# A change to a kernel

A Trainium2 kernel in Tile. Each change is traced through the code before it is run; then its result is given, and at the end why.

## The inputs

From the reference program:

~~~python
D_MODEL = 1024
BATCH = 1
SEQ = 256
DEPTH = 2
D_CONV = D_MODEL // 2
CONV_WIDTH = 31
D_SSM = D_MODEL // 2
SSM_GROUP = 16
N_SSM_GROUPS = D_SSM // SSM_GROUP
SSM_STATE = 64
N_DIR = 2
DT_MIN = 1e-3
DT_MAX = 1e-1
D_IN = 2 * D_CONV + D_SSM + 2 * D_MODEL
D_FF = ((8 * D_MODEL // 3 + 127) // 128) * 128
N_EXPERTS = 8
TOP_K = 2
N_DENSE = (DEPTH + 1) // 2
N_MOE = DEPTH // 2
RMS_EPS = 1e-6
LN_EPS = 1e-5
kernel_name = "hybrid_conv_s5_moe_encoder"
~~~

The reference program's inputs, by name, type and shape:

~~~text
x: float32 [1, 256, 1024]
norm_mix_g: float32 [2, 1024]
w_in: float32 [2, 1024, 3584]
conv_dw_w: float32 [2, 31, 512]
conv_dw_b: float32 [2, 512]
conv_ln_g: float32 [2, 512]
conv_ln_b: float32 [2, 512]
w_conv_proj: float32 [2, 512, 1024]
ssm_a_re: float32 [2, 2, 32, 64]
ssm_a_im: float32 [2, 2, 32, 64]
ssm_log_dt: float32 [2, 2, 32]
ssm_b_re: float32 [2, 32, 64, 16]
ssm_b_im: float32 [2, 32, 64, 16]
ssm_c_re: float32 [2, 2, 32, 16, 64]
ssm_c_im: float32 [2, 2, 32, 16, 64]
ssm_d: float32 [2, 512]
ssm_w_glu: float32 [2, 512, 512]
ssm_b_glu: float32 [2, 512]
w_ssm_proj: float32 [2, 512, 1024]
w_out: float32 [2, 1024, 1024]
norm_ffn_g: float32 [2, 1024]
ffn_w_gate: float32 [1, 1024, 2816]
ffn_w_up: float32 [1, 1024, 2816]
ffn_w_down: float32 [1, 2816, 1024]
router_w: float32 [1, 1024, 8]
router_b: float32 [1, 8]
moe_w_gate: float32 [1, 8, 1024, 2816]
moe_w_up: float32 [1, 8, 1024, 2816]
moe_w_down: float32 [1, 8, 2816, 1024]
final_norm_g: float32 [1024]
~~~

## The kernel

This version passes the check below. Parts that the changes do not touch are left out, as marked.

~~~python
# ... lines 1 to 5 stand in the diff
from concourse import mybir
F32 = mybir.dt.float32
F32R = mybir.dt.float32r
I32 = mybir.dt.int32
U32 = mybir.dt.uint32
AF = mybir.ActivationFunctionType
ALU = mybir.AluOpType
PSUM = bass.MemoryType.PSUM
DRAM = bass.MemoryType.DRAM
T = 256
D = 1024
DC = 512
DIN = 3584
DFF = 2816
NE = 8
NG = 32
CW = 31
CAP = 128
NB = DFF // 256
# ... lines 25 to 30 stand in the diff
def _cols():
    c, n = {}, 0
    for name, k in (("gmix", 8), ("gffn", 8), ("dwb", 4), ("lng", 4),
                    ("lnb", 4), ("bglu", 4), ("dskip", 4)):
        for l in range(2):
            c[name, l] = (n, k)
            n += k
    for name, k in (("gfin", 8), ("rw", 64), ("rb", 8), ("are", 64), ("aim", 64), ("ldt", 64)):
# ... lines 39 to 41 left out
COLS, NPAR = _cols()
class Body:
# ... lines 44 to 47 left out
    def dump(self, name, ap):
        if name in self.dbg:
            self.nc.gpsimd.dma_start(self.dbg[name], ap)
# ... lines 51 to 55 left out
    def mul(self, out, a, b):
        return self.tt(out, a, b, ALU.mult)
    def add(self, out, a, b):
        return self.tt(out, a, b, ALU.add)
    def sub(self, out, a, b):
        return self.tt(out, a, b, ALU.subtract)
    def stt(self, out, a, s, b, op0, op1):
        return self.nc.vector.scalar_tensor_tensor(out, a, s, b, op0=op0, op1=op1)
    def split(self, raw, n):
        h = self.hlp.tile([128, n], F32R, name="wh")
        lo = self.hlp.tile([128, n], F32R, name="wl")
# ... lines 67 to 70 left out
        raw = self.rawp.tile([128, 1024], F32, name="raw")
        self.nc.sync.dma_start(raw, w)
        return raw.rearrange("p (k f) -> p k f", k=nk)
    def unit(self, w, nk):
        raw = self.raw_unit(w, nk).rearrange("p k f -> p (k f)")
        return tuple(t.rearrange("p (k f) -> p k f", k=nk) for t in self.split(raw, 1024))
    def mm(self, out, l, r, start, stop, **kw):
        return self.nc.tensor.matmul(out, l, r, start=start, stop=stop, **kw)
# ... lines 79 to 82 left out
    def tr(self, out, in_):
        return self.nc.tensor.transpose(out, in_, self.ident)
# ... lines 85 to 91 left out
        for _ in range(3):
# ... lines 93 to 95 left out
    def bcast_tok(self, rs, name, bufs=1):
        ps = self.misc()
        for b in range(2):
            self.tr(ps[:, b * 128:(b + 1) * 128], rs[:, b:b + 1].to_broadcast([128, 128]))
        out = self.smallp.tile([128, T], F32, name=name, bufs=bufs)
        self.nc.scalar.copy(out, ps[:, :T])
        return out
    def misc(self):
        return self.psm.tile([128, 512], F32, name="misc")
    def mix(self):
        return self.psx.tile([128, 512], F32, name="mix")
    def acc(self):
        return self.psa.tile([128, 512], F32, name="acc")
    def h4(self, name, shape, dt=F32):
        return self.h4p.tile(shape, dt, name=name, tag="h4")
    def tb(self, name, shape, dt=F32):
        return self.tbp.tile(shape, dt, name=name, tag="tb")
    def tw(self, name, shape, dt=F32):
        return self.twp.tile(shape, dt, name=name, tag="tb")
    def t2(self, name, shape, dt=F32):
        return self.t2p.tile(shape, dt, name=name, tag="t2")
    def c2(self, name, shape, dt=F32):
        return self.c2p.tile(shape, dt, name=name, tag="c2")
    def slot(self, name, shape, dt=F32):
        return self.sp.tile(shape, dt, name=name, tag="slot")
    def tok_sum(self, tiles):
# ... lines 122 to 134 stand in the diff
        hh = self.hp.tile([128, 8, T], F32R, name="hh")
        hl = self.hp.tile([128, 8, T], F32R, name="hl")
        for k in range(8):
            nc.scalar.activation(hh[:, k], x[:, k], AF.Copy, scale=g[:, k:k + 1])
            self.stt(hl[:, k], x[:, k], g[:, k:k + 1], hh[:, k].bitcast(F32), ALU.mult, ALU.subtract)
        return (hh, hl) + self.rms_stat()
    def sq_sum(self):
        tiles = []
        for i in range(4):
            sq = self.c2("sq", [128, 2, T])
            self.nc.scalar.activation(sq, self.x[:, 2 * i:2 * i + 2], AF.Square)
            tiles += [sq[:, 0], sq[:, 1]]
        return self.tok_sum(tiles)
    def rms_of(self, ss):
        v = self.smallp.tile([128, 2], F32, name="rms_v")
        self.nc.vector.tensor_scalar(v, ss, 1.0 / D, 1e-6, op0=ALU.mult, op1=ALU.add)
        rs = self.smallp.tile([128, 2], F32, name="rms_s")
        self.rsqrt(rs, v, 2)
        return rs
    def rms_stat(self):
        rs = self.rms_of(self.sq_sum())
        return rs, self.bcast_tok(rs, "rstdb", 2)
    def consts(self):
        nc, cp = self.nc, self.cp
# ... lines 159 to 161 left out
        xs = self.a["xt"].rearrange("(k p) t -> p k t", p=128)
# ... lines 163 to 166 left out
        self.ident = cp.tile([128, 128], F32, name="ident")
        nc.vector.tensor_scalar(self.ident, ji, 0, None, op0=ALU.is_equal)
        self.ones = cp.tile([128, 1], F32, name="ones")
        nc.vector.memset(self.ones, 1.0)
        self.bgh = cp.tile([128, 8], F32, name="bgh")
        n0, k0 = COLS["bglu", 0]
        nc.vector.tensor_scalar(self.bgh, self.par[:, n0:n0 + 8], 0.5, None, op0=ALU.mult)
    def ssm_powers(self):
        nc = self.nc
        buf = self.tb("buf", [128, 1024])
        n = [0]
        def t(name, w=64):
            n[0] += w
            return buf[:, n[0] - w:n[0]]
        are, aim, ldt = self.col("are"), self.col("aim"), self.col("ldt")
        dt, mag, ang, k, r, ab, sn, cs = (t(n) for n in ("dt", "mag", "ang", "kk", "rr", "ab", "sn", "cs"))
# ... lines 183 to 188 stand in the diff
        nc.vector.tensor_scalar(k, k, -magic, None, op0=ALU.add)
        c1 = 6.28125
        c2 = float(np.float32(int((2 * math.pi - c1) * 2 ** 21) / 2 ** 21))
        c3 = 2 * math.pi - c1 - c2
        self.stt(r, k, -c1, ang, ALU.mult, ALU.add)
        self.stt(r, k, -c2, r, ALU.mult, ALU.add)
        self.stt(r, k, -c3, r, ALU.mult, ALU.add)
        lim = 3.1415925
        nc.vector.tensor_scalar(r, r, lim, -lim, op0=ALU.min, op1=ALU.max)
        self.stt(ab, r, -1.0, r, ALU.mult, ALU.max)
        nc.vector.tensor_scalar(ab, ab, -1.0, math.pi / 2, op0=ALU.mult, op1=ALU.add)
        nc.scalar.activation(sn, r, AF.Sin)
        nc.scalar.activation(cs, ab, AF.Sin)
        pw = self.setp2.tile([128, 2, 9, 2, NG], F32, name="pw")
# ... lines 203 to 221 left out
    def ssm_q(self):
        nc = self.nc
        are, aim = self.col("are"), self.col("aim")
        buf = self.tb("bufq", [128, 5, 64])
        a1r, a1i = self.pw[:, :, 1, 0], self.pw[:, :, 1, 1]
        def v(x):
            return x.rearrange("p (l g) -> p l g", l=2)
        q = self.setp2.tile([128, 2, 2, NG], F32, name="q")
        self.q = q
        nre, den, d2, t1, t2 = (buf[:, i] for i in range(5))
        nc.vector.tensor_scalar(v(nre), a1r, -1.0, None, op0=ALU.add)
        self.mul(den, are, are)
        self.mul(d2, aim, aim)
        self.add(den, den, d2)
        nc.vector.reciprocal(den, den)
        self.mul(t1, nre, are)
        self.mul(v(t2), a1i, v(aim))
        self.add(t1, t1, t2)
        self.mul(q[:, :, 0], v(t1), v(den))
        self.mul(v(t1), a1i, v(are))
# ... lines 242 to 252 stand in the diff
                    ps = slice(64 * h, 64 * h + 64)
                    src = pw[ps, :, plane, :].rearrange("p m g -> p g m")[:, :, (m0, m1)[h]]
                    if sign < 0:
                        nc.scalar.mul(tab[ps, i, :, j], src, -1.0)
                    else:
                        nc.scalar.copy(tab[ps, i, :, j], src)
        return tab
    def table(self, out, g0, ca, cb, tab, op):
        gs = slice(g0, g0 + 4)
# ... lines 262 to 264 left out
        def cc(x):
            return x[:, gs][:, :, None, :].to_broadcast([128, 4, 16, 16])
        def pp(i):
            return tab[:, i, gs].rearrange("p g r m -> p g (r m)")[:, :, :, None].to_broadcast([128, 4, 16, 16])
        self.mul(big(out), cc(ca), pp(0))
        self.mul(big(tmp), cc(cb), pp(1))
        self.tt(out, out, tmp, op)
    def load_b(self, l):
        b = self.tb("b", [128, 2, NG, 16])
        self.nc.scalar.dma_start(b, self.a["bc"][l, 0].rearrange("p (v g c) -> p v g c", v=2, g=NG))
        return b
    def ssm_prep_in(self, l):
        nc = self.nc
        pw = self.pw[:, l]
        a8 = self.ap.tile([128, 2, 2, NG], F32, name="a8", bufs=2)
        for i in range(2):
# ... lines 281 to 294 stand in the diff
                g, r = divmod(4 * j + k, 2)
# ... lines 296 to 306 stand in the diff
        qr = self.q[:, l, 0][:, :, None].to_broadcast([128, NG, 16])
        qi = self.q[:, l, 1][:, :, None].to_broadcast([128, NG, 16])
        self.mul(c1, c[:, 1], qi)
        self.mul(cp[:, 0], c[:, 0], qr)
        self.sub(cp[:, 0], cp[:, 0], c1)
        c1 = self.t2("c1", [128, NG, 16])
        self.mul(c1, c[:, 1], qr)
        self.mul(cn, c[:, 0], qi)
        self.add(cp[:, 1], cn, c1)
        cm = self.t2("cm", [128, NG, 16])
        nc.scalar.mul(cm, cp[:, 1], -1.0)
        gd = [self.dp.tile([15, 16, 4, 2, 16], F32, name=f"gd{l}_{q}") for q in range(4)]
        return (cp, cm), pt, gd
    def half_t(self, cp, pt, g0):
# ... lines 321 to 330 stand in the diff
        bd = self.t2("bd", [128, 8, 2, 2, 16])
        gs = slice(8 * q, 8 * q + 8)
        nc.gpsimd.memset(bd, 0.0)
        for h in range(2):
            ps = slice(64 * h, 64 * h + 64)
            for r in range(2):
                nc.gpsimd.tensor_copy(bd[ps, :, r, h], b[ps, r, gs])
        ps = self.misc()
        for s in range(2):
            for p in range(4):
                g = 4 * s + p
                for r in range(2):
                    self.mm(ps[32 * p:32 * p + 32, s * 128:(s + 1) * 128],
                            bd[:, g, r].rearrange("p h c -> p (h c)"), tq[s][:, p, r], r == 0, r == 1)
        for s in range(2):
            for p in range(4):
                g = 4 * s + p
                for r in range(2):
                    self.mm(ps[32 * p:32 * p + 16, 256 + s * 16:256 + (s + 1) * 16],
                            b[:, r, 8 * q + g], (cp[:, 0, 8 * q + g], cm[:, 8 * q + g])[r], r == 0, r == 1)
        gsb = self.t2("gsb", [128, 9, 2, 16])
        nc.scalar.copy(gsb[:, 1:9].rearrange("p m s c -> p s m c"),
                       ps[:, :256].rearrange("p (s m c) -> p s m c", s=2, m=8))
        for p in range(4):
            nc.scalar.copy(gsb[32 * p:32 * p + 16, 0].rearrange("p s c -> p (s c)"),
                           ps[32 * p:32 * p + 16, 256:288])
        for p in range(4):
            for eng, m0, n, r0, g0 in ((nc.gpsimd, 7, 8, 0, 0), (nc.scalar, 0, 7, 16, 2)):
                eng.dma_start(gd[m0:m0 + n, :, p].rearrange("m c s d -> c m (s d)"),
                              gsb[32 * p + r0:32 * p + r0 + 16, g0:g0 + n].rearrange("c m s d -> c m (s d)"))
    def load_w3(self, gd):
        w = self.tb("w", [128, 8, 4, 2, 16])
# ... lines 363 to 411 stand in the diff
        ev = eb.rearrange("p k r g -> p r g k")
# ... lines 413 to 437 stand in the diff
        self.nc.scalar.activation(h, v, AF.Copy, scale=scale)
        if scale == 1.0:
            self.sub(lo, v, h.bitcast(F32))
        else:
            self.stt(lo, v, scale, h.bitcast(F32), ALU.mult, ALU.subtract)
        return h, lo
    def dense(self, ps, wh, wl, ah, al, n, f):
# ... lines 445 to 599 stand in the diff
        hs = [self.gtp.tile([128, 4, HSW], F32, name="hs", tag="gate") for _ in range(2)]
        dv = d.rearrange("(j i c) t -> c j i t", j=2, i=4)
        for j in range(2):
# ... lines 603 to 628 stand in the diff
        tiles = []
        for i in range(2):
            s = slice(2 * i, 2 * i + 2)
            self.stt(cv[:, s], ps[:, None, :T].to_broadcast([128, 2, T]), -1.0 / DC, cv[:, s], ALU.mult, ALU.add)
# ... lines 633 to 650 stand in the diff
        yield
        dw, dt = [], []
        for q in range(4):
            d = []
            for i in range(2):
                d.append(self.put_by(f"dw{q}_{i}", self.half_w1(b, pb, 8 * q + 4 * i)))
                yield
            dw.append(d)
        cp, pt, gd = self.ssm_prep_out(1)
        yield
        for q in range(4):
            tq = []
# ... lines 663 to 673 left out
    def fetch(self, ds):
        out = []
        for d in ds:
            t = self.tb("ft", [128, 4, 2, 128])
            self.nc.sync.dma_start(t.rearrange("p g r m -> p (g r m)"), d)
            out.append(t)
        return out
    def ffn(self):
        nc = self.nc
        hh, hl, rs, rb = self.rms(self.col("gffn", 0))
        rb2 = rb[:, None, :].to_broadcast([128, 2, T])
        dn = self.psx.tile([128, 8, T], F32, name="dn")
        park = self.park()
        def first(b):
            pss = []
            for w in ("f_gate", "f_up"):
                ps = self.acc()
                for f in range(2):
                    wh, wl = self.unit(self.a[w][2 * b + f], 8)
# ... lines 693 to 695 left out
            g, up = gu[:, 0], gu[:, 1]
# ... lines 697 to 701 left out
            ah, al = aa[:, 0], aa[:, 1]
# ... lines 703 to 705 left out
        def second(b, ah, al):
            for k in range(2):
                wh, wl = self.unit(self.a["f_down"][2 * b + k], 1)
                for d in range(8):
                    s = slice(d * 128, d * 128 + 128)
                    self.mm3(dn[:, d], wh[:, 0, s], wl[:, 0, s], ah[:, k], al[:, k],
                             b == 0 and k == 0 and d % 2 == 0, b == NB - 1 and k == 1,
                             skip_group_check=True)
# ... lines 714 to 720 left out
        for _ in park:
            pass
        for i in range(4):
            xs = self.x[:, 2 * i:2 * i + 2]
            self.add(xs, xs, dn[:, 2 * i:2 * i + 2])
        self.dump("xf", self.x)
    def route(self):
# ... lines 728 to 731 left out
        xg = self.slot("xg", [128, 8, T])
# ... lines 733 to 738 left out
        ss = self.sq_sum()
        lt = self.rp.tile([8, T], F32, name="lt")
        nc.scalar.copy(lt, psl[0:8, :T])
        ps = self.acc()
        for b in range(2):
            nc.tensor.transpose(ps[:, b * 8:b * 8 + 8], lt[:, b * 128:(b + 1) * 128], self.ident[0:8, 0:8])
        rs = self.rms_of(ss)
# ... lines 746 to 749 left out
        for b in range(2):
# ... lines 751 to 765 left out
            s2 = sp.tile([128, NE], F32, name="s2", bufs=2)
# ... lines 767 to 771 left out
        ps = self.misc()
# ... lines 773 to 842 left out
        return pool.tile([128, 2048], F32, name="raw")
    def expert(self, e, xh, xl, gate, rs, oh):
        nc = self.nc
        gu, wd = self.a["m_gu"][e], self.a["m_down"][e]
        py = self.psx.tile([128, D], F32, name="py")
        def first(b):
            pg = self.acc()
            for i in range(2):
                raw = self.raw8()
                nc.sync.dma_start(raw, gu[b, i])
                for h in range(2):
                    wh, wl = self.split(raw[:, 1024 * h:1024 * h + 1024], 1024)
# ... lines 855 to 860 left out
            sl = self.ep.tile([128, 256], F32, name="sl", bufs=2)
# ... lines 862 to 864 left out
        def second(b, sl):
            pt = self.misc()
            for i in range(2):
                self.tr(pt[:, i * 128:(i + 1) * 128], sl[:, i * 128:(i + 1) * 128])
            ah = self.ep.tile([128, 2, 128], F32R, name="mah", bufs=2)
            al = self.ep.tile([128, 2, 128], F32R, name="mal", bufs=2)
            pv = pt[:, :256].rearrange("p (k s) -> p k s", k=2)
# ... lines 872 to 875 left out
            for k in range(2):
                wh, wl = self.split(raw[:, 1024 * k:1024 * k + 1024], 1024)
# ... lines 878 to 883 left out
        sl = first(0)
# ... lines 885 to 888 left out
        ps = self.misc()
# ... lines 890 to 893 left out
        yh = self.ep.tile([128, D], F32R, name="yh")
        yl = self.ep.tile([128, D], F32R, name="yl")
        nc.scalar.activation(yh, py, AF.Copy, scale=gate)
# ... lines 897 to 934 left out
                py = self.psx.tile([128, D], F32, name="py")
# ... lines 936 to 966 left out
        nc, cp = self.nc, self.cp
# ... lines 968 to 972 left out
        self.before = cp.tile([128, 128], F32, name="before")
        nc.vector.tensor_scalar(self.before, io, 0, None, op0=ALU.is_gt)
# ... lines 975 to 978 left out
        rs, rb = self.rms_stat()
# ... lines 980 to 993 left out
        self.hp = self.pool(c, "hp", 1)
        self.hvp = self.pool(c, "hv", 2)
# ... lines 996 to 1084 left out
    cdg = np.zeros((2, 4, 4, 32, 4, 8, 32), np.float32)
# ... lines 1086 to 1116 left out
~~~

## The check

Each version is built for the chip and then run in the instruction-level simulator with its race detector on. The run must end, and the outputs must be finite and agree with the reference within bounds. A version can fail by a data race, a semaphore race, a deadlock, NaN or inf, wrong values, a read of memory that it has not written, or a refusal by the build. The simulator fills memory that was never written with NaN and refuses most reads of bytes that still belong to an earlier tile. Tile gives a tile its slot at its first write; tiles of one tag take their slots in the order in which the code first writes them, while other ready work may be reordered; a deadlock over slots is found when the kernel is built.

## Change 1, to the kernel above

~~~diff
--- before.py
+++ after.py
@@ -1,5 +1,6 @@
 import math
-from contextlib import ExitStack
+from collections import deque
+from contextlib import ExitStack, contextmanager
 import numpy as np
 import concourse.bass as bass
 import concourse.tile as tile
@@ -25,6 +26,7 @@
 NTB = 8
 PAD = 1152
 NRA, NRB, NHL = 6, 2, 5
+ORDERED = (mybir.EngineType.PE, mybir.EngineType.DVE, mybir.EngineType.Activation)
 HCW = T + 32
 HSW = T + 28
 _COLS = []
@@ -122,13 +124,28 @@
         ps = self.misc()
         n = len(tiles)
         for k, t in enumerate(tiles):
-            self.mm(ps[0:1, :T], self.ones, t, k == 0, k == n - 1)
-        row = self.smallp.tile([1, T], F32, name="row", bufs=1)
-        self.nc.scalar.copy(row, ps[0:1, :T])
-        ps = self.misc()
-        for b in range(2):
-            self.nc.tensor.transpose(ps[:, b:b + 1], row[:, b * 128:(b + 1) * 128], self.ident[0:1, 0:1])
+            for b in range(2):
+                self.mm(ps[:, b:b + 1], t[:, b * 128:(b + 1) * 128], self.ones, k == 0 and b == 0, k == n - 1,
+                        skip_group_check=True)
         return ps[:, :2]
+    @contextmanager
+    def ordered(self):
+        bb = self.nc.cur_bb
+        traced = bb.bb.instructions
+        mark = traced[-1]
+        yield
+        assert self.nc.cur_bb is bb
+        start = next(k for k in reversed(range(len(traced))) if traced[k] is mark) + 1
+        prev = {}
+        for i in traced[start:]:
+            if i.engine not in ORDERED:
+                continue
+            if i.engine in prev:
+                self.tc.add_manual_dep(
+                    i, prev[i.engine].name,
+                    mybir.DependencyInfo(mybir.DependencyClass.NoSync, mybir.DependencyReason.DATA),
+                    reason="ordered")
+            prev[i.engine] = i
     def rms(self, g):
         nc = self.nc
         x = self.x
@@ -183,6 +200,7 @@
         nc.scalar.activation(dt, ldt, AF.Exp)
         self.mul(mag, are, dt)
         nc.scalar.activation(mag, mag, AF.Exp)
+        yield
         self.mul(ang, aim, dt)
         magic = 12582912.0
         nc.vector.tensor_scalar(k, ang, 1.0 / (2 * math.pi), magic, op0=ALU.mult, op1=ALU.add)
@@ -242,11 +260,10 @@
         self.mul(t2, nre, aim)
         self.sub(t1, t1, t2)
         self.mul(q[:, :, 1], v(t1), v(den))
-    def power_table(self, l, spec, m0, m1):
+    def power_table(self, l, spec, m0, m1, tab):
         nc = self.nc
         pw = self.pw[:, l]
         out = []
-        tab = self.tb("tab", [128, 2, NG, 2, 8])
         for i, cols in enumerate(spec):
             for j, (plane, sign) in enumerate(cols):
                 for h in range(2):
@@ -281,14 +298,15 @@
             nc.gpsimd.tensor_copy(a8[:, 0, i], pw[:, 8, 0])
         nc.scalar.mul(a8[:, 1, 0], pw[:, 8, 1], -1.0)
         nc.gpsimd.tensor_copy(a8[:, 1, 1], pw[:, 8, 1])
-        pb = self.power_table(l, (((0, 1), (1, 1)), ((1, -1), (0, 1))), slice(0, 8), slice(7, None, -1))
+        pb = self.power_table(l, (((0, 1), (1, 1)), ((1, -1), (0, 1))), slice(0, 8), slice(7, None, -1),
+                              self.tb("tab", [128, 2, NG, 2, 8]))
         return a8, pb
-    def build_w1(self, b, pb, q):
-        return [self.half_w1(b, pb, 8 * q + 4 * i) for i in range(2)]
-    def half_w1(self, b, pb, g0):
-        wt = self.tb("wt", [128, 4, 2, 128])
+    def half_w1_table(self, b, pb, g0):
         w = self.tw("w", [128, 4, 2, 128])
         self.table(w, g0, b[:, 0], b[:, 1], pb, ALU.add)
+        return w
+    def half_w1_turn(self, w):
+        wt = self.tb("wt", [128, 4, 2, 128])
         for j in range(2):
             ps = self.misc()
             for k in range(4):
@@ -296,11 +314,14 @@
                 self.tr(ps[:, k * 128:(k + 1) * 128], w[:, g, r])
             self.nc.scalar.copy(wt[:, 2 * j:2 * j + 2].rearrange("p g r m -> p (g r m)"), ps)
         return wt
+    def half_w1(self, b, pb, g0):
+        return self.half_w1_turn(self.half_w1_table(b, pb, g0))
     def ssm_prep_out(self, l):
         nc = self.nc
         c = self.tb("c", [128, 2, NG, 16])
         nc.scalar.dma_start(c, self.a["bc"][l, 1].rearrange("p (v g c) -> p v g c", v=2, g=NG))
-        pt = self.power_table(l, (((0, 1), (1, -1)), ((1, 1), (0, 1))), slice(1, 9), slice(8, 0, -1))
+        pt = self.power_table(l, (((0, 1), (1, -1)), ((1, 1), (0, 1))), slice(1, 9), slice(8, 0, -1),
+                              (self.slot if l == 0 else self.tb)("tabo", [128, 2, NG, 2, 8]))
         cp = self.tb("cp", [128, 2, NG, 16])
         cn = self.t2("cn", [128, NG, 16])
         c1 = self.t2("c1", [128, NG, 16])
@@ -321,10 +342,6 @@
         t = self.tb("tq", [128, 4, 2, 128])
         self.table(t, g0, cp[0][:, 0], cp[0][:, 1], pt, ALU.subtract)
         return t
-    def build_t(self, b, cp, pt, gd, q):
-        tq = [self.half_t(cp, pt, 8 * q + 4 * i) for i in range(2)]
-        self.build_g(b, cp, gd, q, tq)
-        return tq
     def build_g(self, b, cp, gd, q, tq):
         nc = self.nc
         cp, cm = cp
@@ -363,49 +380,47 @@
         src = bass.AP(tensor=gd.tensor, offset=gd.offset, ap=[[128, 128], [2048, 8], [1, 128]])
         self.nc.gpsimd.dma_start(w.rearrange("p t a s c -> p t (a s c)"), src)
         return w
-    def ssm_in(self, u, w1s):
-        nc = self.nc
-        xx = self.h4("xx", [128, 4, 2, 8, 16])
-        for q in range(4):
-            nc.vector.transpose(xx[:, q].rearrange("p g j c -> p j g c"),
-                                u[:, q].rearrange("p (k j) -> p j k", j=8)[:, ::-1])
-        up = self.h4("up", [128, 8, 128])
-        for i in range(2):
-            ps = self.mix()
-            for j in range(4):
-                q, g2 = divmod(4 * i + j, 2)
-                self.tr(ps[:, j * 128:(j + 1) * 128], xx[:, q, g2].rearrange("p j c -> p (j c)"))
-            nc.scalar.copy(up[:, 4 * i:4 * i + 4].rearrange("p s m -> p (s m)"), ps)
-        eb = self.slot("eb", [128, 32, 2, NG])
-        for q in range(4):
-            w1 = w1s[q]
-            ps = self.mix()
+    def ssm_turn(self, u, up, i):
+        xx = self.h4("xx", [128, 2, 2, 8, 16])
+        for j in range(2):
+            self.nc.vector.transpose(xx[:, j].rearrange("p g j c -> p j g c"),
+                                     u[:, 2 * i + j].rearrange("p (k j) -> p j k", j=8)[:, ::-1])
+        ps = self.mix()
+        for j in range(4):
+            q, g2 = divmod(j, 2)
+            self.tr(ps[:, j * 128:(j + 1) * 128], xx[:, q, g2].rearrange("p j c -> p (j c)"))
+        self.nc.scalar.copy(up[:, 4 * i:4 * i + 4].rearrange("p s m -> p (s m)"), ps)
+    def ssm_sums(self, up, w1, q):
+        ps = self.mix()
+        for g2 in range(2):
+            for p in range(4):
+                self.mm(ps[32 * p:32 * p + 32, g2 * 256:(g2 + 1) * 256],
+                        up[:, 2 * q + g2, 32 * p:32 * p + 32],
+                        w1[g2][:, p].rearrange("p r m -> p (r m)"), True, True)
+        et = self.c2("et", [128, 2, 256])
+        self.nc.scalar.copy(et.rearrange("p g m -> p (g m)"), ps)
+        return et
+    def ssm_sums_turn(self, eb, et, q):
+        nc = self.nc
+        ps = self.mix()
+        pv = ps.rearrange("p (r g m) -> p r g m", r=2, g=2)
+        for r in range(2):
             for g2 in range(2):
-                for p in range(4):
-                    self.mm(ps[32 * p:32 * p + 32, g2 * 256:(g2 + 1) * 256],
-                            up[:, 2 * q + g2, 32 * p:32 * p + 32],
-                            w1[g2][:, p].rearrange("p r m -> p (r m)"), True, True)
-            et = self.c2("et", [128, 2, 256])
-            nc.scalar.copy(et.rearrange("p g m -> p (g m)"), ps)
-            ps = self.mix()
-            pv = ps.rearrange("p (r g m) -> p r g m", r=2, g=2)
-            for r in range(2):
-                for g2 in range(2):
-                    last = self.tr(pv[:, r, g2], et[:, g2, r * 128:(r + 1) * 128])
-            pk = ps.rearrange("p (r g k) -> p r g k", r=2, g=8)
-            ev = eb[:, :, :, 8 * q:8 * q + 8].rearrange("p k r g -> p r g k")
-            nc.scalar.copy(ev[0:64], pk[0:64])
-            nc.scalar.copy(ev[64:128, :, :, ::-1], pk[64:128])
-        return up, eb, last.ins
-    def ssm_scan(self, eb, a8):
-        nc = self.nc
-        for k in range(1, 31):
+                self.tr(pv[:, r, g2], et[:, g2, r * 128:(r + 1) * 128])
+        pk = ps.rearrange("p (r g k) -> p r g k", r=2, g=8)
+        ev = eb[:, :, :, 8 * q:8 * q + 8].rearrange("p k r g -> p r g k")
+        nc.scalar.copy(ev[0:64], pk[0:64])
+        nc.scalar.copy(ev[64:128, :, :, ::-1], pk[64:128])
+    def ssm_scan(self, eb, a8, k0, k1):
+        for k in range(k0, k1):
             p = self.smallp.tile([128, 2, NG], F32, name="sc_p")
             q = self.smallp.tile([128, 2, NG], F32, name="sc_q")
             self.mul(p, eb[:, k - 1], a8[:, 0])
             self.mul(q, eb[:, k - 1, ::-1], a8[:, 1])
             self.add(p, p, eb[:, k])
-            last = self.add(eb[:, k], p, q)
+            self.add(eb[:, k], p, q)
+    def ssm_states(self, eb):
+        nc = self.nc
         s2 = self.slot("s2", [128, 2, NG, 32])
         nc.gpsimd.memset(s2[0:64, :, :, 0:1], 0.0)
         nc.gpsimd.memset(s2[64:128, :, :, 31:32], 0.0)
@@ -413,25 +428,20 @@
         for r in range(2):
             nc.scalar.copy(s2[0:64, r, :, 1:32], ev[0:64, r, :, 0:31])
             nc.vector.tensor_copy(s2[64:128, r, :, 0:31], ev[64:128, r, :, 30::-1])
-        return s2, last.ins
-    def ssm_out(self, l, u, up, s2, ts):
-        nc = self.nc
-        y = self.h4("y", [128, 4, T])
+        return s2
+    def ssm_out(self, l, y, u, up, s2, tq, w3, q):
         ds = self.col("dskip", l)
-        for q in range(4):
-            tq, w3 = ts[q]
-            ps = self.mix()
-            for g2 in range(2):
-                for p in range(4):
-                    g = g2 * 4 + p
-                    o = ps[32 * p:32 * p + 32, g2 * 128:(g2 + 1) * 128]
-                    self.mm(o, s2[:, 0, 8 * q + g], tq[g2][:, p, 0], True, False)
-                    self.mm(o, s2[:, 1, 8 * q + g], tq[g2][:, p, 1], False, False)
-                    self.mm(o, up[:, 2 * q + g2, 32 * p:32 * p + 32], w3[:, :, p, g2], False, True)
-            nc.vector.transpose(y[:, q].rearrange("p (k t) -> p t k", t=8),
-                                ps[:, :256].rearrange("p (g t c) -> p t g c", g=2, t=8))
-            self.stt(y[:, q], u[:, q], ds[:, q:q + 1], y[:, q], ALU.mult, ALU.add)
-        return y
+        ps = self.mix()
+        for g2 in range(2):
+            for p in range(4):
+                g = g2 * 4 + p
+                o = ps[32 * p:32 * p + 32, g2 * 128:(g2 + 1) * 128]
+                self.mm(o, s2[:, 0, 8 * q + g], tq[g2][:, p, 0], True, False)
+                self.mm(o, s2[:, 1, 8 * q + g], tq[g2][:, p, 1], False, False)
+                self.mm(o, up[:, 2 * q + g2, 32 * p:32 * p + 32], w3[:, :, p, g2], False, True)
+        self.nc.vector.transpose(y[:, q].rearrange("p (k t) -> p t k", t=8),
+                                 ps[:, :256].rearrange("p (g t c) -> p t g c", g=2, t=8))
+        self.stt(y[:, q], u[:, q], ds[:, q:q + 1], y[:, q], ALU.mult, ALU.add)
     def hl_small(self, pool, tag, v, n, scale=1.0):
         h = pool.tile([128, n, T], F32R, name="h", tag=tag)
         lo = pool.tile([128, n, T], F32R, name="lo", tag=tag)
@@ -445,155 +455,302 @@
         s = slice(f * 128, f * 128 + 128)
         for k in range(n):
             self.mm3(ps, wh[:, k, s], wl[:, k, s], ah(k), al(k), k == 0, k == n - 1)
-    def project(self, w, l, f4, ah, al):
-        wh, wl = self.unit(self.a[w][l, f4], 4)
+    def stream(self, specs, ahead=2):
+        specs, ready = deque(specs), deque()
+        def get():
+            while specs and len(ready) <= ahead:
+                ready.append(self.unit(*specs.popleft()))
+            return ready.popleft()
+        return get
+    def project(self, get, ah, al):
+        wh, wl = get()
         ps = self.acc()
         for f in range(2):
             self.dense(ps[:, f * T:(f + 1) * T], wh, wl, lambda k: ah[:, k], lambda k: al[:, k], 4, f)
         return ps.rearrange("p (f t) -> p f t", f=2)
     def mixer(self, l):
-        nc = self.nc
+        with self.ordered():
+            self.mixer_in_order(l)
+    def mixer_in_order(self, l):
+        nc, x = self.nc, self.x
         w_in = self.a["w_in"][l]
         plain = l == 0
         g = self.col("gmix", l)
         early = ExitStack()
-        if l == 0:
+        later, sides, firsts = [], [], []
+        def step(new=()):
+            for s in firsts:
+                next(s, None)
+            todo, later[:] = later[:], list(new)
+            for f in todo:
+                f()
+            for s in sides[:]:
+                if next(s, self) is self:
+                    sides.remove(s)
+        tail = ([(self.a["w_cproj"][l, f], 4) for f in range(2)] + [(self.a["w_glu"][l, f], 4) for f in range(2)]
+                + [(self.a["w_cproj"][l, f], 4) for f in range(2, 4)]
+                + [(self.a["w_sproj"][l, f], 4) for f in range(4)] + [(self.a["w_out"][l, f], 8) for f in range(8)])
+        order = [8, 9, 10, 11, 0, 1, 4, 5, 2, 3, 6, 7] + list(range(12, 28))
+        if plain:
             self.tbp = self.pool(early, "tb0", 14)
             self.twp = self.pool(early, "tw0", 4)
             self.sp = self.pool(early, "slots0", 2)
             xnp = self.pool(early, "xn", 1)
+            xg = xnp.tile([128, 8, T], F32, name="xg")
             b = self.load_b(0)
-            self.ssm_powers()
-            a8, pb = self.ssm_prep_in(0)
+            powers = self.ssm_powers()
+            next(powers)
+            for k in range(8):
+                nc.scalar.activation(xg[:, k], x[:, k], AF.Copy, scale=g[:, k:k + 1])
+            sqs = []
+            for i in range(4):
+                if i % 2 == 0:
+                    sq4 = self.gtp.tile([128, 4, T], F32, name="sq4", tag="gate")
+                sq = sq4[:, 2 * (i % 2):2 * (i % 2) + 2]
+                self.mul(sq, x[:, 2 * i:2 * i + 2], x[:, 2 * i:2 * i + 2])
+                sqs += [sq[:, 0], sq[:, 1]]
+            for _ in powers:
+                pass
         else:
             dw, dt, gd, a8 = self.parked
-        if plain:
-            rs, rb = self.rms_stat()
-            xn = xnp.tile([128, 8, T], F32, name="xn")
-            for k in range(8):
-                self.stt(xn[:, k], self.x[:, k], g[:, k:k + 1], rb, ALU.mult, ALU.mult)
-        else:
-            hh, hl, rs, rb = self.rms(g)
-            rb2 = rb[:, None, :].to_broadcast([128, 2, T])
-        def z(f0):
+            get = self.stream([(w_in[f], 8) for f in order] + tail)
+            hh = self.hp.tile([128, 8, T], F32R, name="hh")
+            hl = self.hp.tile([128, 8, T], F32R, name="hl")
+            sqs = []
+            for i in range(4):
+                if i % 2 == 0:
+                    sq4 = self.gtp.tile([128, 4, T], F32, name="sq4", tag="gate")
+                sq = sq4[:, 2 * (i % 2):2 * (i % 2) + 2]
+                for k in (2 * i, 2 * i + 1):
+                    nc.scalar.activation(hh[:, k], x[:, k], AF.Copy, scale=g[:, k:k + 1])
+                    self.stt(hl[:, k], x[:, k], g[:, k:k + 1], hh[:, k].bitcast(F32), ALU.mult, ALU.subtract)
+                nc.scalar.activation(sq, x[:, 2 * i:2 * i + 2], AF.Square)
+                sqs += [sq[:, 0], sq[:, 1]]
+            w1s = [self.fetch(d) for d in dw]
+        rb2 = []
+        def z(f0, done):
             ps = self.acc()
             for f in range(2):
                 o = ps[:, f * T:(f + 1) * T]
                 if plain:
                     w = self.raw_unit(w_in[f0 // 128 + f], 8)
                     for k in range(8):
-                        self.mm(o, w[:, k], xn[:, k], k == 0, k == 7)
+                        self.mm(o, w[:, k], xg[:, k], k == 0, k == 7)
                 else:
-                    wh, wl = self.unit(w_in[f0 // 128 + f], 8)
+                    wh, wl = get()
                     self.dense(o, wh, wl, lambda k: hh[:, k], lambda k: hl[:, k], 8, 0)
-            return ps.rearrange("p (f t) -> p f t", f=2)
-        def z_copy(out, f0):
-            ps = z(f0)
+                if f == 0:
+                    step()
+            step([lambda: done(ps.rearrange("p (f t) -> p f t", f=2))])
+        def z_tanh(out, f0):
+            def done(ps):
+                self.mul(out, ps, rb2[0])
+                nc.scalar.activation(out, out, AF.Tanh, scale=0.5)
+            z(f0, done)
+        u = self.h4("u", [128, 4, T])
+        up = self.h4("up", [128, 8, 128])
+        eb = self.slot("eb", [128, 32, 2, NG])
+        def stats():
+            yield
+            ss = self.tok_sum(sqs)
+            rs = self.rms_of(ss)
+            yield
+            rb = self.bcast_tok(rs, "rstdb", 2)
+            rb2.append(rb[:, None, :].to_broadcast([128, 2, T]))
+        def u_done(i):
+            def f(ps):
+                self.mul(u[:, 2 * i:2 * i + 2], ps, rb2[0])
+            return f
+        ts = []
+        def ssm():
             if plain:
-                nc.scalar.copy(out, ps)
+                w = self.half_w1_table(b, pb, 0)
+                w1h, ets = [], []
+                for h in range(11):
+                    if h == 2:
+                        for i in range(2):
+                            self.ssm_turn(u, up, i)
+                    if h >= 2 and h % 2 == 0:
+                        q = h // 2 - 1
+                        if q < 4:
+                            ets.append(self.ssm_sums(up, w1h[2 * q:2 * q + 2], q))
+                    if h >= 3 and h % 2 == 1:
+                        q = h // 2 - 1
+                        if q < 4:
+                            self.ssm_sums_turn(eb, ets[q], q)
+                    if h < 8:
+                        w1h.append(self.half_w1_turn(w))
+                        if h < 7:
+                            w = self.half_w1_table(b, pb, 4 * h + 4)
+                    if h == 7:
+                        self.ssm_q()
+                    if h == 8:
+                        cp, pt, gd_ = self.ssm_prep_out(0)
+                    if h < 9:
+                        yield
+                tqs = []
+                for h in range(9):
+                    if h and h % 2 == 0:
+                        q = h // 2 - 1
+                        self.build_g(b, cp, gd_[q], q, tqs[2 * q:2 * q + 2])
+                        ts.append((tqs[2 * q:2 * q + 2], self.load_w3(gd_[q])))
+                    if h < 8:
+                        tqs.append(self.half_t(cp, pt, 4 * h))
+                        yield
+                k = 1
+                while k < 31:
+                    self.ssm_scan(eb, a8, k, min(k + 4, 31))
+                    k += 4
+                    yield
             else:
-                self.mul(out, ps, rb2)
-        def z_tanh(out, f0):
-            ps = z(f0)
-            if not plain:
-                self.mul(out, ps, rb2)
-                ps = out
-            nc.scalar.activation(out, ps, AF.Tanh, scale=0.5)
-        w1s = [self.build_w1(b, pb, q) if l == 0 else self.fetch(dw[q]) for q in range(4)]
-        u = self.h4("u", [128, 4, T])
-        for i in range(2):
-            z_copy(u[:, 2 * i:2 * i + 2], 1024 + 256 * i)
-        self.dump(f"u{l}", u)
-        up, eb, last_in = self.ssm_in(u, w1s)
+                for i in range(2):
+                    self.ssm_turn(u, up, i)
+                yield
+                ets = []
+                for q in range(5):
+                    if q:
+                        self.ssm_sums_turn(eb, ets[q - 1], q - 1)
+                    if q < 4:
+                        ets.append(self.ssm_sums(up, w1s[q], q))
+                        yield
+                for q in range(4):
+                    ts.append((self.fetch(dt[q]), self.load_w3(gd[q])))
+                for k in range(1, 31):
+                    self.ssm_scan(eb, a8, k, k + 1)
+                    if k % 3:
+                        yield
+            ts.append(self.ssm_states(eb))
+        firsts.append(stats())
+        z(1024, u_done(0))
+        if plain:
+            a8, pb = self.ssm_prep_in(0)
+            ssm0 = ssm()
+        z(1280, u_done(1))
+        if plain:
+            next(ssm0)
+        step()
+        if plain:
+            sides.append(ssm0)
+        else:
+            sides.append(ssm())
         hc = self.hcp.tile([128, 4, HCW], F32, name="hc")
         nc.gpsimd.memset(hc[:, :, 0:15], 0.0)
         nc.gpsimd.memset(hc[:, :, T + 15:], 0.0)
         hss = []
-        with self.tc.issue_after(last_in) if l == 0 else ExitStack():
-            for i in range(2):
+        def glu(i, gt):
+            def done(ps):
                 s = slice(2 * i, 2 * i + 2)
-                z_copy(hc[:, s, 15:15 + T], 256 * i)
-                gt = self.c2("gt", [128, 2, T])
-                z_tanh(gt, 512 + 256 * i)
-                self.stt(hc[:, s, 15:15 + T], gt, 1.0, hc[:, s, 15:15 + T], ALU.add, ALU.mult)
-                hss += self.shifted(l, i, hc[:, s])
-        self.dump(f"eb{l}", eb)
-        s2, last = self.ssm_scan(eb, a8)
-        if l == 0:
-            self.ssm_q()
-            cp, pt, gd = self.ssm_prep_out(0)
-        cv = self.conv(l, hss, hc[:, :, :T])
+                self.mul(gt, ps, rb2[0])
+                nc.scalar.activation(gt, gt, AF.Tanh, scale=0.5)
+                later.append(lambda: self.stt(hc[:, s, 15:15 + T], gt, 1.0, hc[:, s, 15:15 + T], ALU.add, ALU.mult))
+                later.append(lambda: hss.extend(self.shifted(l, i, hc[:, s])))
+            return done
+        for i in range(2):
+            s = slice(2 * i, 2 * i + 2)
+            gt = self.c2("gt", [128, 2, T])
+            z(256 * i, lambda ps, s=s: self.mul(hc[:, s, 15:15 + T], ps, rb2[0]))
+            z(512 + 256 * i, glu(i, gt))
+        cv = hc[:, :, :T]
         gates = [[], []]
-        def z_gates(bb):
-            with self.tc.issue_after(last_in) if l == 0 else ExitStack():
-                for i in range(4):
-                    if i % 2 == 0:
-                        t = self.gtp.tile([128, 4, T], F32, name="gate", tag="gate")
-                    gates[bb].append(t[:, 2 * (i % 2):2 * (i % 2) + 2])
-                    z_tanh(gates[bb][i], 1536 + 1024 * bb + 256 * i)
-        def conv_out():
-            ch = self.hvp.tile([128, 4, T], F32R, name="h", tag="hv")
-            cl = self.hvp.tile([128, 4, T], F32R, name="lo", tag="hv")
-            for i in range(2):
-                s = slice(2 * i, 2 * i + 2)
-                nc.scalar.activation(ch[:, s], cv[:, s], AF.Copy)
-                self.sub(cl[:, s], cv[:, s], ch[:, s].bitcast(F32))
-            for f4 in range(4):
-                ps = self.project("w_cproj", l, f4, ch, cl)
-                self.stt(gates[0][f4], gates[0][f4], 1.0, ps, ALU.add, ALU.mult)
-        z_gates(0)
-        self.conv_norm(l, cv)
-        if l == 1:
-            conv_out()
-        ts = []
+        def z_gate():
+            n = len(gates[0]) + len(gates[1])
+            gate = gates[n // 4]
+            if n % 2 == 0:
+                self.gate_tile = self.gtp.tile([128, 4, T], F32, name="gate", tag="gate")
+            t = self.gate_tile[:, 2 * (n % 2):2 * (n % 2) + 2]
+            gate.append(t)
+            z_tanh(t, 1536 + 256 * n)
+        def conv(h):
+            ps = self.mix()
+            for j in range(2):
+                self.conv_tile(l, 2 * h + j, ps[:, j * T:j * T + T], hss[2 * h + j])
+                if j == 1:
+                    later.append(lambda: self.conv_bias(l, h, ps, cv))
+                step()
+        step()
+        step()
+        conv(0)
+        z_gate()
+        conv(1)
+        sides.append(self.conv_norm(l, cv))
+        for i in range(6):
+            z_gate()
+        while len(sides):
+            step()
+        s2 = ts.pop()
+        y = self.h4("y", [128, 4, T])
         for q in range(4):
-            tq = self.build_t(b, cp, pt, gd[q], q) if l == 0 else self.fetch(dt[q])
-            ts.append((tq, self.load_w3(gd[q])))
-        z_gates(1)
-        y = self.ssm_out(l, u, up, s2, ts)
-        self.dump(f"y{l}", y)
-        early.close()
-        if l == 0:
+            self.ssm_out(l, y, u, up, s2, *ts[q], q)
+        z_gate()
+        if plain:
+            early.close()
             self.open_rest()
+            get = self.stream(tail)
         gt = self.h4("gt", [128, 4, T])
-        nc.scalar.activation(gt, y, AF.Square)
-        nc.vector.tensor_scalar(gt, gt, 0.044715, 1.0, op0=ALU.mult, op1=ALU.add)
-        self.mul(gt, gt, y)
-        nc.scalar.activation(gt, gt, AF.Tanh, scale=math.sqrt(2.0 / math.pi))
-        self.stt(y, gt, 1.0, y, ALU.add, ALU.mult)
-        yh, yl = self.hl_small(self.h4p, "h4", y, 4)
-        if l == 0:
-            conv_out()
+        ch = self.hvp.tile([128, 4, T], F32R, name="h", tag="hv")
+        cl = self.hvp.tile([128, 4, T], F32R, name="lo", tag="hv")
+        for i in range(2):
+            s = slice(2 * i, 2 * i + 2)
+            nc.scalar.activation(ch[:, s], cv[:, s], AF.Copy)
+            self.sub(cl[:, s], cv[:, s], ch[:, s].bitcast(F32))
+        def conv_out(f4):
+            ps = self.project(get, ch, cl)
+            later.append(lambda: self.stt(gates[0][f4], gates[0][f4], 1.0, ps, ALU.add, ALU.mult))
+        yh = self.h4("h", [128, 4, T], F32R)
+        yl = self.h4("lo", [128, 4, T], F32R)
+        for i in range(2):
+            s = slice(2 * i, 2 * i + 2)
+            nc.scalar.activation(gt[:, s], y[:, s], AF.Square)
+            nc.vector.tensor_scalar(gt[:, s], gt[:, s], 0.044715, 1.0, op0=ALU.mult, op1=ALU.add)
+            self.mul(gt[:, s], gt[:, s], y[:, s])
+            nc.scalar.activation(gt[:, s], gt[:, s], AF.Tanh, scale=math.sqrt(2.0 / math.pi))
+        step()
+        conv_out(0)
+        for i in range(2):
+            s = slice(2 * i, 2 * i + 2)
+            self.stt(y[:, s], gt[:, s], 1.0, y[:, s], ALU.add, ALU.mult)
+            nc.scalar.activation(yh[:, s], y[:, s], AF.Copy)
+            self.sub(yl[:, s], y[:, s], yh[:, s].bitcast(F32))
+        step()
+        conv_out(1)
+        step()
         for f2 in range(2):
-            ps = self.acc()
-            wh, wl = self.unit(self.a["w_glu"][l, f2], 4)
-            for f in range(2):
-                self.dense(ps[:, f * T:(f + 1) * T], wh, wl, lambda k: yh[:, k], lambda k: yl[:, k], 4, f)
+            ps = self.project(get, yh, yl)
+            if f2:
+                step()
             for f in range(2):
                 ff = 2 * f2 + f
-                nc.scalar.activation(gt[:, ff], ps[:, f * T:(f + 1) * T], AF.Tanh, scale=0.25,
+                nc.scalar.activation(gt[:, ff], ps[:, f], AF.Tanh, scale=0.25,
                                      bias=self.bgh[:, 4 * l + ff:4 * l + ff + 1])
-        self.stt(y, gt, 1.0, y, ALU.add, ALU.mult)
-        sh, sl = self.hl_small(self.h4p, "h4", y, 4, 0.25)
+        sh = self.h4("h", [128, 4, T], F32R)
+        sl = self.h4("lo", [128, 4, T], F32R)
+        for i in range(2):
+            conv_out(2 + i)
+            s = slice(2 * i, 2 * i + 2)
+            self.stt(y[:, s], gt[:, s], 1.0, y[:, s], ALU.add, ALU.mult)
+            nc.scalar.activation(sh[:, s], y[:, s], AF.Copy, scale=0.25)
+            self.stt(sl[:, s], y[:, s], 0.25, sh[:, s].bitcast(F32), ALU.mult, ALU.subtract)
+            step()
         gc, gs = gates
         mh = self.hp.tile([128, 8, T], F32R, name="hh")
         ml = self.hp.tile([128, 8, T], F32R, name="hl")
-        for f4 in range(4):
+        def merge(f4, ps):
             s = slice(2 * f4, 2 * f4 + 2)
-            ps = self.project("w_sproj", l, f4, sh, sl)
             m = self.c2("m", [128, 2, T])
             self.stt(m, gs[f4], 1.0, ps, ALU.add, ALU.mult)
             self.add(m, m, gc[f4])
             nc.scalar.activation(mh[:, s], m, AF.Copy, scale=0.5)
             self.stt(ml[:, s], m, 0.5, mh[:, s].bitcast(F32), ALU.mult, ALU.subtract)
+        for f4 in range(4):
+            merge(f4, self.project(get, sh, sl))
         for i in range(4):
             ps = self.acc()
             for f in range(2):
-                wh, wl = self.unit(self.a["w_out"][l, 2 * i + f], 8)
+                wh, wl = get()
                 self.dense(ps[:, f * T:(f + 1) * T], wh, wl, lambda k: mh[:, k], lambda k: ml[:, k], 8, 0)
-            xs = self.x[:, 2 * i:2 * i + 2]
+            xs = x[:, 2 * i:2 * i + 2]
             self.add(xs, xs, ps.rearrange("p (f t) -> p f t", f=2))
-        self.dump(f"xm{l}", self.x)
+        self.dump(f"xm{l}", x)
     def shifted(self, l, i, hc):
         d = self.dp.tile([256, HCW], F32, name=f"hc{l}_{i}")
         self.nc.gpsimd.dma_start(d.rearrange("(j p) t -> p j t", j=2), hc)
@@ -603,26 +760,20 @@
             for a in range(4):
                 self.nc.gpsimd.dma_start(hs[j][32 * a:32 * a + 32], dv[:, j, :, a:a + HSW])
         return hs
-    def conv(self, l, hss, cv):
-        nc = self.nc
+    def conv_tile(self, l, c, o, hs):
+        dg = self.dgp.tile([128, 4, 8, 32], F32, name="dg")
+        self.nc.sync.dma_start(dg.rearrange("p i m c -> p (i m c)"), self.a["cdg"][l, c])
+        for m in range(8):
+            for i in range(4):
+                self.mm(o[32 * i:32 * i + 32], dg[:, i, m], hs[:, i, 4 * m:4 * m + T], m == 0, m == 7)
+    def conv_bias(self, l, h, ps, cv):
         dwb = self.col("dwb", l)
-        for h in range(2):
-            ps = self.mix()
-            for j in range(2):
-                c = 2 * h + j
-                dg = self.dgp.tile([128, 4, 8, 32], F32, name="dg")
-                nc.sync.dma_start(dg.rearrange("p i m c -> p (i m c)"), self.a["cdg"][l, c])
-                for m in range(8):
-                    for i in range(4):
-                        self.mm(ps[32 * i:32 * i + 32, j * T:j * T + T], dg[:, i, m],
-                                hss[c][:, i, 4 * m:4 * m + T], m == 0, m == 7)
-            for j in range(2):
-                nc.scalar.activation(cv[:, 2 * h + j], ps[:, j * T:j * T + T], AF.Identity, scale=0.5,
-                                     bias=dwb[:, 2 * h + j:2 * h + j + 1])
-        self.dump(f"cv{l}", cv)
-        return cv
+        for j in range(2):
+            c = 2 * h + j
+            self.nc.scalar.activation(cv[:, c], ps[:, j * T:j * T + T], AF.Identity, scale=0.5, bias=dwb[:, c:c + 1])
     def conv_norm(self, l, cv):
         nc = self.nc
+        yield
         ps = self.misc()
         for c in range(4):
             self.mm(ps[:, :T], self.onesm, cv[:, c], c == 0, c == 3)
@@ -633,18 +784,21 @@
             sq = self.c2("sq", [128, 2, T])
             nc.scalar.activation(sq, cv[:, s], AF.Square)
             tiles += [sq[:, 0], sq[:, 1]]
+        yield
         ss = self.tok_sum(tiles)
         va = self.smallp.tile([128, 2], F32, name="va")
         nc.vector.tensor_scalar(va, ss, 1.0 / DC, 1e-5, op0=ALU.mult, op1=ALU.add)
         rl = self.smallp.tile([128, 2], F32, name="rl")
         self.rsqrt(rl, va, 2)
+        yield
         rlb = self.bcast_tok(rl, "rlb")
         lng, lnb = self.col("lng", l), self.col("lnb", l)
         for i in range(2):
             s = slice(2 * i, 2 * i + 2)
             self.mul(cv[:, s], cv[:, s], rlb[:, None, :].to_broadcast([128, 2, T]))
-            for c in range(2 * i, 2 * i + 2):
-                nc.scalar.activation(cv[:, c], cv[:, c], AF.Silu, scale=lng[:, c:c + 1], bias=lnb[:, c:c + 1])
+        yield
+        for c in range(4):
+            nc.scalar.activation(cv[:, c], cv[:, c], AF.Silu, scale=lng[:, c:c + 1], bias=lnb[:, c:c + 1])
     def park(self):
         b = self.load_b(1)
         a8, pb = self.ssm_prep_in(1)
~~~

### Trace

1. The diff, in order.
   - Imports and `ORDERED` (PE, DVE, Activation).
   - `tok_sum`: sums go straight to `misc` columns 0 and 1; `row` is removed.
   - `ordered()`: adds same-engine NoSync edges.
   - `ssm_powers` becomes a generator. `power_table` takes `tab`. `half_w1` is split in two.
   - `tabo` uses tag `slot` on layer 0. `build_w1` and `build_t` are removed.
   - `ssm_in`, `ssm_scan` and `ssm_out` are cut into pieces (`xx`, `up`, `eb`, `et`, `mix`).
   - `stream` prefetches weight units (`wh`, `wl`).
   - `mixer` is rewritten with `step`, `later`, `sides` and `firsts`, plus `sq4` on tag `gate`.
   - `conv` becomes `conv_tile` and `conv_bias`; `conv_norm` becomes a generator.

2. `tok_sum`: `k == 0 and b == 0` is the only start, while two column groups are open in one bank. Does the second group lose a sum? The start matmul has M=128, so it clears the bank's bits on all four quadrants and writes column 0. The k=0, b=1 matmul finds column 1 clear and overwrites. For k=1..7 both columns accumulate. The Trainium skill's PSUM page gives exactly this idiom for disjoint columns. Shapes: stationary [128,128], moving [128,1], output [128,1], which is the token-major result that the old transposes produced. It closes.

3. `stats` against `rb2`. `z(1024)`, f=0: `step` reaches the first yield. Its end: `tok_sum` and `rms_of` run, and `later=[u_done(0)]`. `z(1280)`, f=0: `firsts` runs before `todo`, so `rb2` is filled and then `u_done(0)` reads `rb2[0]`. `u_done(1)` runs at the bare `step()`, before `sides` gets the ssm generator on layer 1. On layer 0 `next(ssm0)` runs only h=0, which does not touch `u`; `ssm_turn` comes at h=2. Every byte of `u` is written before it is read.

4. The scaling on layer 0. Now `xg` = x·g without rstd; `u_done`, the `hc` lambda, `glu` and `z_tanh` each multiply by `rb2[0]`. The token axis is the free axis of `ps`, and the factor is [128,2,T]. The values match.

5. `glu` and `hss`. `glu(0)`'s done runs in the f=0 step of `z(256)` and appends stt and `shifted` to the already replaced `later`; the end step runs them. For i=1, the two bare `step()` calls run done, then stt and `shifted`. So `hss` holds four tiles before `conv(0)`. `glu` binds `i` and `gt` as parameters and the `hc` lambda binds `s=s`, so no late binding occurs. `conv_bias(0)` overwrites `hc[:, 0:2, :T]` after the DMA that reads it is traced; Tile orders that pair.

6. Weight order on layer 1: z takes 8,9; 10,11; 0,1; 4,5; 2,3; 6,7; then 12..27 in eight gates. `order` lists the same. Tail use is cproj 0,1, glu 0,1, cproj 2,3, sproj 0..3, out 0..7, equal to `tail`. `get` holds one unit in use and two ahead. With NHL=5, if that is the `wh`/`wl` depth, a prefetch waits only on units already consumed.

7. Forced order and slots: can an engine wait on a slot freed later in its own order? Tag `acc`: the evacuation of z(n) is traced after the first f of z(n+1) and before z(n+2), so two slots suffice. Tag `c2`: on layer 1 `gt` is live beside et2, then `ssm_sums_turn(2)` frees et2 before et3, so two live at most; on layer 0 likewise. No cycle appears.

8. Tag `gate`: sq4a, sq4b, four `hs`, four gates. Even with four slots, hs10 takes sq4a after `tok_sum`, and the first gate write falls in `conv(1)`'s first step, after `conv(0)` has read hs00. Gates 3 and 4 follow `conv(1)`. It closes.

9. Tag `slot`, layer 0, two slots: `eb` (h=3), `tabo` (h=8), `s2`. `s2` needs the slot of `tabo`, whose last reader is `half_t` at h=7 of the second loop, before any scan. Sizes: `tabo` 1024 floats against 2048 for `eb`. It closes.

10. Tag `tb`, layer 0, 14 slots. Before `c`: b, buf, tab, eight wt and bufq make 12. Late: b, cp, eight tq and three w3 make 13; the fourth w3 is traced after the last `build_g`. All are 4 KiB or less. It fits.

11. Tag `mix`: `conv` keeps a bank across a `step`. Could `ssm_sums` need one in between? Layer 0: h=1..8 run in the four z calls, h=9 in the first bare step. Layer 1: q=4 runs at the end of the third z. Both finish before `conv(0)`. No overlap.

12. Layer 1 `tb`: dt and w3 come to 12 fetches, now traced before the gates. The pool depth line is left out. If it were NTB=8, the last fetches would wait for `ssm_out(0)`, behind the gate matmuls in PE order. Do they block the gates' raw loads on sync? The sync engine is not in `ORDERED`, so ready raw loads may be scheduled ahead of a fetch with no slot. It closes on that, less firmly than the others.

13. Tag `h4`: u, xx, up, xx, then y, gt, h, lo; the second h, lo follow the glu matmuls. At most four live, as in the old code. `early.close()` follows the last read of `xg`, tq and s2. The pending gate done reads only PSUM, `rb2` and the gate tile, none printed as belonging to `early`.

14. `ordered()`: `traced[k] is mark` relies on list entries keeping their identity, and edges point from each instruction to its predecessor in trace order, so they form no cycle by themselves. How the builder's list behaves is not printed.

15. Forecast: no fault is established. The riskiest new access is the PE-ordered wait for slots on layer 1, closed by sync lying outside `ORDERED`; the two-column sum in `tok_sum` is closed by its single start. A pass is expected, with deadlock as the leading alternative.

Verdict before the run: it passes the check (chance of passing: 77 in 100).

### Result

The version passed the check. It also gave the right result on a Trainium2 chip.

## Why change 1 passed

A near version deadlocked:

~~~text
DeadlockException: Deadlock detected!
Tile dg_5725 (needed by I-5726, InstDMACopy from kernel.py::764) is waiting for a slot of tag 'dg' (without tag= or offset=, a tile's tag is its name) of pool 'dg' (bufs=2); all of that tag's slots are held by dg_5556, dg_5596.
Tile sq_2291 (needed by I-2292, InstActivation from kernel.py::161) is waiting for a slot of tag 'c2' of pool 'c2' (bufs=3); all of that tag's slots are held by sq_2285, sq_2287, sq_2289.
Tile acc_2478 (needed by I-2485, InstMatmult from kernel.py::80) is waiting for a slot of tag 'acc' (without tag= or offset=, a tile's tag is its name) of pool 'psa' (bufs=2); all of that tag's slots are held by acc_2332, acc_2393.
[cut]
~~~

From that version to this one:

~~~diff
--- before.py
+++ after.py
@@ -124,7 +124,8 @@
         ps = self.misc()
         n = len(tiles)
-        for b in range(2):
-            for k, t in enumerate(tiles):
-                self.mm(ps[:, b:b + 1], t[:, b * 128:(b + 1) * 128], self.ones, k == 0, k == n - 1)
+        for k, t in enumerate(tiles):
+            for b in range(2):
+                self.mm(ps[:, b:b + 1], t[:, b * 128:(b + 1) * 128], self.ones, k == 0 and b == 0, k == n - 1,
+                        skip_group_check=True)
         return ps[:, :2]
     @contextmanager
~~~

The place that could break is the slot life of the `sq` tiles. `sq_sum` traces four `self.c2("sq", [128, 2, T])` tiles before `tok_sum` reads any, and the message gives `c2` as `bufs=3`. The fourth Square must wait until the first tile has had its last read.

In the passing version `for b in range(2)` is inside `for k, t in enumerate(tiles)`. k=0 and k=1 both come from the first `sq` tile, so four matmuls finish with it and free its slot for the fourth Square.

The near version ran all eight k for b=0 first. Its b=0 matmuls at k=6 and k=7 need the fourth tile, while the other three are held for the b=1 matmuls traced later. The message agrees: `sq_2291` waits, all slots held by `sq_2285, sq_2287, sq_2289`. The waits of `dg_5725` and `acc_2478` likely follow from that cycle; the message is cut and names no full cycle.

Interleaving opens two sums in one bank, so only `k == 0 and b == 0` starts. By the Trainium skill's PSUM page, column 1's first matmul then finds clear bits and overwrites.

The deciding rule is Tile's: a slot frees after its tile's last reader. It shows in the code and the message.

The trace in hindsight. The forecast was right. Step 2 decided part of it: the single start keeps both column sums sound.

The slot cycle was missed. Step 2 followed the loop for written bits only, and step 7 counted `c2` inside the mixer but not in `sq_sum`, where four tiles meet three slots. Step 15 therefore named another access as riskiest.

Step 6 (`NHL` as the `wh`/`wl` depth), step 12 (pool depth and scheduling on sync), step 13 (the `h4` depth) and step 14 (the builder's list) rested on left-out lines or a guess. The pass settles that none of these stops the build.

To carry over. When a reduction starts reading each input tile more than once, check that the loop order finishes all reads of one tile before it needs a tile beyond the pool's slots; if that leaves several sums open in one PSUM bank on the same quadrants, check that no matmul there but the first has the start flag.
